# A change to a kernel

A Trainium2 kernel in raw Bass. Each change is traced through the code before it is run; then its result is given, and at the end why.

## The inputs

From the reference program:

~~~python
D_MODEL = 1024
BATCH = 1
SEQ = 512
DEPTH = 1
N_FOURIER_GROUPS = 4
FOURIER_GROUP_DIM = 128
FOURIER_WIDTH = N_FOURIER_GROUPS * FOURIER_GROUP_DIM
DIL_PATTERNS = ((128, 1), (512, 4), (2048, 16))
N_DIL_GROUPS = 3
HEADS_PER_DIL_GROUP = 4
DIL_HEAD_DIM = 64
DIL_HEADS = N_DIL_GROUPS * HEADS_PER_DIL_GROUP
DIL_WIDTH = DIL_HEADS * DIL_HEAD_DIM
DIL_OUT_WIDTH = HEADS_PER_DIL_GROUP * DIL_HEAD_DIM
MEM_LEN = 256
MEM_HEADS = 4
MEM_HEAD_DIM = 128
MEM_WIDTH = MEM_HEADS * MEM_HEAD_DIM
N_BRANCHES = 3
COL_A_END = FOURIER_WIDTH
COL_B_END = COL_A_END + 3 * DIL_WIDTH
COL_C_END = COL_B_END + MEM_WIDTH
COL_TOTAL = COL_C_END + N_BRANCHES * D_MODEL
REL_BUCKETS = 32
REL_MAX_DIST = 1024
PEER_HEADS = 8
PEER_KEYS = 128
PEER_EXPERTS = PEER_KEYS * PEER_KEYS
PEER_QUERY_DIM = 128
PEER_HALF = PEER_QUERY_DIM // 2
PEER_TOPK = 16
PEER_CHUNK = 128
ALPHA = (2.0 * DEPTH) ** 0.25
BETA = (8.0 * DEPTH) ** -0.25
LN_EPS = 1e-5
NEG_INF = -1e30
_drawn_inputs = setup_inputs
def setup_inputs(seed: int = 0) -> dict:
    key = jax.random.key(seed)
    ks = jax.random.split(key, 24)
    f32 = jnp.float32
    def nrm(k, shape, scale):
        return jax.random.normal(k, shape, f32) * scale
    return {
        "x": nrm(ks[0], (BATCH, SEQ, D_MODEL), 1.0),
        "mem": nrm(ks[1], (BATCH, MEM_LEN, D_MODEL), 1.0),
        "rel_bias": nrm(ks[2], (REL_BUCKETS, DIL_HEADS), 0.5),
        "ln0_g": 1.0 + nrm(ks[3], (D_MODEL,), 0.02),
        "ln0_b": nrm(ks[4], (D_MODEL,), 0.02),
        "w_in": nrm(ks[5], (DEPTH, D_MODEL, COL_TOTAL), D_MODEL ** -0.5),
        "b_in": nrm(ks[6], (DEPTH, COL_TOTAL), 0.02),
        "w_a": nrm(ks[7], (DEPTH, FOURIER_WIDTH, D_MODEL), FOURIER_WIDTH ** -0.5),
        "w_b": nrm(ks[8], (DEPTH, DIL_OUT_WIDTH, D_MODEL), DIL_OUT_WIDTH ** -0.5),
        "w_c": nrm(ks[9], (DEPTH, MEM_WIDTH, D_MODEL), MEM_WIDTH ** -0.5),
        "w_mem_kv": nrm(ks[10], (DEPTH, D_MODEL, 2 * MEM_WIDTH), D_MODEL ** -0.5),
        "w_o": nrm(ks[11], (DEPTH, D_MODEL, D_MODEL), BETA * D_MODEL ** -0.5),
        "ln1_g": 1.0 + nrm(ks[12], (DEPTH, D_MODEL), 0.02),
        "ln1_b": nrm(ks[13], (DEPTH, D_MODEL), 0.02),
        "w_pq": nrm(ks[14], (DEPTH, D_MODEL, PEER_HEADS * PEER_QUERY_DIM), D_MODEL ** -0.5),
        "sub_keys1": nrm(ks[15], (DEPTH, PEER_KEYS, PEER_HALF), PEER_HALF ** -0.5),
        "sub_keys2": nrm(ks[16], (DEPTH, PEER_KEYS, PEER_HALF), PEER_HALF ** -0.5),
        "u_tab": nrm(ks[17], (DEPTH, PEER_EXPERTS, D_MODEL), D_MODEL ** -0.5),
        "v_tab": nrm(ks[18], (DEPTH, PEER_EXPERTS, D_MODEL), BETA),
        "ln2_g": 1.0 + nrm(ks[19], (DEPTH, D_MODEL), 0.02),
        "ln2_b": nrm(ks[20], (DEPTH, D_MODEL), 0.02),
    }
def setup_inputs(seed=0):
    import zlib
    import numpy as np
    out = dict(_drawn_inputs(seed))
    spreads = {}
    factors = {'b_in': 3.191, 'ln2_g': 2.836, 'ln2_b': 2.949}
    for name, (base, spread) in spreads.items():
        noise = np.random.default_rng([zlib.crc32(name.encode()), seed]).standard_normal(out[name].shape)
        drawn = base * np.exp(spread * noise) if base else spread * noise
        out[name] = __import__('jax').numpy.asarray(drawn.astype(out[name].dtype))
    for name, factor in factors.items():
        out[name] = (out[name] * factor).astype(out[name].dtype)
    return out
~~~

## The kernel

This version passes the check below. Parts that the changes do not touch are left out, as marked.

~~~python
from contextlib import ExitStack
import math
import numpy as np
import concourse.bass as bass
from concourse import mybir
F32 = mybir.dt.float32
F32R = mybir.dt.float32r
F16 = mybir.dt.float16
U32 = mybir.dt.uint32
I32 = mybir.dt.int32
ALU = mybir.AluOpType
ACT = mybir.ActivationFunctionType
AX = mybir.AxisListType
P = 128
# ... lines 15 to 18 left out
GT = 2
GW = GT * P
# ... lines 21 to 28 left out
HD = 64
# ... lines 30 to 35 left out
ALPHA = 2.0 ** 0.25
EPS = 1e-5
RSQRT_GUESS = float(0x5F3759DF)
HEADS = 8
TOPK = 16
KEYS = 128
# ... lines 42 to 44 left out
GATHER = (0, 1)
DENSE = (2, 3)
DN = len(DENSE) * HEADS
GN = len(GATHER) * HEADS
STEPS = DN + GN
ROWS = 5
TAB_RING = 3
KEY_ROWS = KEYS
CHUNKS = 2
CW = KEYS // CHUNKS
BT = 8
BATCHES = GW // BT
LAG = TOPK + 9
PAIRS_IN = GN * TOPK + LAG
TOP_AT = 6
GATE_UP = 2.0 ** 15
# ... lines 61 to 69 stand in the diff
ZA, QK, VV, QC, GA = range(0, 2), range(2, 8), range(8, 11), range(11, 13), range(13, 25)
SPLIT = list(QK) + list(QC)
PAIRS = TILES * DIL_HEADS
BRANCH_ORDER = [(2 * jj + i, b) for jj in range(DK // 2) for b in range(3) for i in range(2)]
BRANCH_AT = {key: n for n, key in enumerate(BRANCH_ORDER)}
SIGS = 4
EARLY_GATES = 2
EARLY_NEXT = 8
def tail_pairs(n):
    if n < YO_UNITS:
        return max(0, YO_PAIRS * (n - FIRST_TOPS) // (YO_UNITS - 1 - FIRST_TOPS))
    return min(TAIL_PAIRS, YO_PAIRS + (n + 1 - YO_UNITS) // 2)
def chunk_pairs(c):
    return TAIL_PAIRS + TOP_PAIRS + REST_PAIRS + (X_PAIRS[0] + V_PAIRS[0] if c else 0)
def x_pairs(c, b):
    return chunk_pairs(c) + X_PAIRS[c] * b // BATCHES
def v_pairs(c, i):
    return x_pairs(c, BATCHES) + V_PAIRS[c] * i // CW
class Units:
    def __init__(self):
        self.index, self.bank, self.reader, self.ordinal, self.before = {}, {}, {}, {}, {}
        self.emptied = {"act": 0, "dve": 0}
        self.owner = [None] * BANKS
        self.turn = 0
    def add(self, key, reader, bank=None, width=1):
        if bank is None:
            bank, self.turn = self.turn, (self.turn + 1) % BANKS
        self.before[key] = {self.owner[b] for b in range(bank, bank + width)} - {None}
        for b in range(bank, bank + width):
            self.owner[b] = key
        self.index[key], self.bank[key], self.reader[key] = len(self.index), bank, reader
        self.emptied[reader] += 1
        self.ordinal[key] = self.emptied[reader]
# ... lines 103 to 114 left out
def query_units(g):
    out = [(("h1T", tile, q), "act") for tile in GROUPS[g] for q in range(2)]
    for n in range(HEADS):
# ... lines 118 to 120 left out
    return out + score_units(g, HEADS - 1)
def tail_units():
    first, second = gate_units(0), gate_units(1)
    return (first + out_units(0) + second[:EARLY_NEXT] + query_units(0) + second[EARLY_NEXT:] + out_units(1)
            + query_units(1))
def dense_units():
    out = []
    for e in range(CW):
# ... lines 129 to 136 stand in the diff
                out.append((("S", (c + 1) * CW + i), "act"))
    return out
def plan():
    u = Units()
    for m in range(2):
# ... lines 142 to 172 left out
    for i in range(PAIRS + 1):
        if i + 1 < PAIRS:
            u.add(("S0", i + 1), "act", bank=2 * ((i + 1) % 2), width=2)
        if i == PAIRS:
            for n, (key, reader) in enumerate(tail[:EARLY_GATES]):
                u.add(key, reader, bank=n)
        if i >= 1:
            u.add(("O", i - 1), "dve", bank=6 + i % 2)
        if i < PAIRS:
            u.add(("T0", i), "act", bank=4)
            u.add(("T1", i), "dve", bank=5)
# ... lines 184 to 195 stand in the diff
def chunk_of(key):
    what, g = key[0:2]
    if what == "h1T":
        return None
# ... lines 200 to 206 left out
def chunk_plan():
# ... lines 208 to 217 left out
    for key, _ in tail_units():
# ... lines 219 to 223 left out
    for i, (key, last) in enumerate(c):
        slot = i % RING if i < late else (i - late) % LATE_RING
        loads[slot] = loads.get(slot, 0) + 1
        out.append((key, last, slot, held.get(slot), 16 * loads[slot]))
        held[slot] = last
    return out, late
def build(nc, x, mem, rel_bias, ln0_g, ln0_b, w_in, b_in, w_a, w_b, w_c, w_mem_kv, w_o,
          ln1_g, ln1_b, w_pq, sub_keys1, sub_keys2, u_tab, v_tab, ln2_g, ln2_b,
# ... lines 232 to 237 stand in the diff
    units, (chunks, late) = plan(), chunk_plan()
    chunk_at = {c[0]: c for c in chunks}
    ctx = ExitStack()
    with ctx:
        def sb(name, shape, dt=F32):
            return ctx.enter_context(nc.sbuf_tensor(name, shape, dt))
        def sem(name):
            return ctx.enter_context(nc.semaphore(name))
# ... lines 246 to 255 left out
        def at(kb, size):
            return arena[:, kb * K:(kb + size) * K]
        h = at(0, 16).rearrange("p (r d) -> p r d", r=TILES)
        hT = at(16, 16).rearrange("p (k s) -> p k s", k=DK)
        gains = at(32, 8).rearrange("p (a d) -> p a d", a=2)
        slot01 = at(40, 16).rearrange("p (s k n) -> p s k n", s=2, k=DK)
        o_0 = at(56, 5).rearrange("p (k s) -> p k s", k=10)
        merged = at(66, 12).rearrange("p (k s) -> p k s", k=DK)
        sig = at(78, 6).rearrange("p (b s) -> p b s", b=SIGS)
        part = at(84, 3).rearrange("p (b s) -> p b s", b=2)
        qT = at(61, 3).rearrange("p (b s) -> p b s", b=2)
        scores = [at(170, 16).rearrange("p (s k) -> p s k", s=GN), at(88, 16).rearrange("p (s k) -> p s k", s=DN)]
        u_ring = at(104, 4 * ROWS).rearrange("p (j d) -> p j d", j=ROWS)
        v_ring = at(124, 4 * ROWS).rearrange("p (j d) -> p j d", j=ROWS)
        ut_ring = at(144, 4 * TAB_RING).rearrange("p (j k e) -> p j k e", j=TAB_RING, k=DK)
        vt_ring = at(156, 4 * TAB_RING).rearrange("p (j d) -> p j d", j=TAB_RING)
        acts = at(40, 64).rearrange("p (e t) -> p e t", e=CW)
# ... lines 273 to 281 stand in the diff
        kT = at(138, 4).rearrange("p (t s) -> p t s", t=4)
        vm = at(142, 4).rearrange("p (m n) -> p m n", m=2)
        v_sb = at(94, 12).rearrange("p (r n) -> p r n", r=TILES)
        B0 = DIL_HEADS * TABLES * P
        bias = arena[:, 66 * K:66 * K + B0].rearrange("p (h j m) -> p h j m", h=DIL_HEADS, j=TABLES)
        prob = at(84, 8).rearrange("p (b k) -> p b k", b=2)
        probT = at(178, 8).rearrange("p (b j q) -> p b j q", b=2, j=8)
        zaT = at(66, 8).rearrange("p (g s) -> p g s", g=4)
        pq = at(74, 16).rearrange("p (r g c) -> p r g c", r=TILES, g=4)
# ... lines 291 to 298 left out
        h_back = u_ring[:, 0:GT, :]
# ... lines 300 to 316 left out
        v12, i12 = sb("v12", [P, 2, TOPK]), sb("i12", [P, 2, TOPK], U32)
        best, pos = sb("best", [P, STEPS, TOPK]), sb("pos", [P, TOPK], U32)
        ab = sb("ab", [P, 2, TOPK], U32)
        iota_f, iota_u = sb("iota_f", [P, TOPK]), sb("iota_u", [P, TOPK], U32)
        iota_x = sb("iota_x", [P, KEYS, BT], F16)
        e12 = sb("e12", [P, 2, TOPK])
        keys_of = sb("keys_of", [P, 2, DN, TOPK])
        experts = sb("experts", [P, GN, TOPK], U32)
        neg_max = sb("neg_max", [P, STEPS])
        gate, gate_sum = sb("gate", [P, STEPS, TOPK]), sb("gate_sum", [P, STEPS])
        gate_inv = sb("gate_inv", [P, STEPS])
        dots, act, coef = sb("dots", [P, 2, TOPK]), sb("act", [P, 2, TOPK]), sb("coef", [P, 2, TOPK])
# ... lines 329 to 336 stand in the diff
        gain_in, ln2_in = sem("gain_in"), sem("ln2_in")
        onehot_in, mask_in, chan_in, fourier_in = sem("onehot_in"), sem("mask_in"), sem("chan_in"), sem("fourier_in")
        beta_out, beta_copied, bias_in = sem("beta_out"), sem("beta_copied"), sem("bias_in")
        ring_in = [sem(f"ring_in{j}") for j in range(RING)]
        full = sem("psum_full")
        emptied = {"act": sem("act_emptied"), "dve": sem("dve_emptied")}
        consts = sem("consts")
        split_ready = sem("split_ready")
        h0_ready, h1_ready = sem("h0_ready"), sem("h1_ready")
        nm_ready, exp_ready, prob_ready = sem("nm_ready"), sem("exp_ready"), sem("prob_ready")
        dve_step = sem("dve_step")
        u_landed = [sem(f"u_landed{j}") for j in range(ROWS)]
        v_landed = [sem(f"v_landed{j}") for j in range(ROWS)]
        u_used, v_used = sem("u_used"), sem("v_used")
        ut_landed = [sem(f"ut_landed{j}") for j in range(TAB_RING)]
        vt_landed = [sem(f"vt_landed{j}") for j in range(TAB_RING)]
        vt_used = sem("vt_used")
        expert_ready, best_ready, gate_ready = sem("expert_ready"), sem("best_ready"), sem("gate_ready")
# ... lines 355 to 361 stand in the diff
        def two_banks(key, lo, hi):
            b = units.bank[key]
            return ps[:, b:b + 2, :].rearrange("p a b -> p (a b)")[:, lo:hi]
        def wait_full(eng, key):
            eng.wait_ge(full, units.index[key] + 1)
        def wait_done(eng, key):
            eng.wait_ge(emptied[units.reader[key]], units.ordinal[key])
        def tokens(g):
            return slice(GROUPS[g][0] * P, GROUPS[g][0] * P + WIDTHS[g])
        def attended_of(r):
            return o[0] if r == 0 else o[1][:, :, (r - 1) * P:r * P]
        def query(g, n):
            return qT[:, (g * HEADS + n) % 2, 0:WIDTHS[g]]
# ... lines 375 to 388 left out
        def _(sp):
            row = lambda a: a.rearrange("(a n) -> a n", a=1).broadcast_to([P, D])
            sp.dma_start(mem_sb, mem[0].rearrange("(m p) d -> p m d", p=P)).then_inc(mem_in, 16)
            def load(i):
                key, _, slot, before, _ = chunks[i]
                what, n = key[0:2]
                if before is not None:
                    wait_full(sp, before)
# ... lines 397 to 402 left out
            for r in range(TILES):
                sp.dma_start(h[:, r, :], x_rows[r]).then_inc(x_in, 16)
            for i in range(1, 5):
                load(i)
            wait_full(sp, ("beta", 5))
            sp.dma_start(cos_t, c_cos.rearrange("(r p) s -> p r s", p=P)).then_inc(fourier_in, 16)
            sp.dma_start(sin_t, c_sin.rearrange("(r p) s -> p r s", p=P)).then_inc(fourier_in, 16)
            for i in range(5, 8):
                load(i)
            sp.wait_ge(beta_out, 16)
# ... lines 413 to 416 left out
            wait_full(sp, ("z", 2 * QK[-1] + 1))
            sp.wait_ge(beta_copied, 16)
# ... lines 419 to 424 left out
            wait_full(sp, ("Yo", 1, DK - 1, 2))
            def u_table(e):
                if e >= TAB_RING:
                    wait_full(sp, ("S", e - TAB_RING))
                sp.dma_start(ut_ring[:, e % TAB_RING], u_cols[e]).then_inc(ut_landed[e % TAB_RING], 16)
            def v_table(e):
                if e >= TAB_RING:
                    sp.wait_ge(vt_used, e - TAB_RING + 1)
                sp.dma_start(vt_ring[:, e % TAB_RING, :], v_tab[0, e * KEYS:(e + 1) * KEYS, :]
                             ).then_inc(vt_landed[e % TAB_RING], 16)
            for e in range(TAB_RING):
                u_table(e)
            sp.wait_ge(h1_ready, TILES)
            sp.dma_start(h_kept.rearrange("p (r d) -> p r d", r=GT), h[:, GT:TILES, :]).then_inc(h_out, 16)
# ... lines 439 to 452 stand in the diff
            for n, t in enumerate(GATHER):
                sp.wait_ge(out_ready, n + 1)
                sp.dma_start(out_rows[t], h[:, t, :]).then_inc(out_stored, 16)
            for n, t in enumerate(DENSE):
                sp.wait_ge(out_ready, GT + n + 1)
                sp.dma_start(out_rows[t], h_back[:, n, :]).then_inc(out_stored, 16)
            sp.wait_ge(out_stored, 16 * TILES)
        @block.gpsimd
        def _(pool):
# ... lines 462 to 464 left out
            nc.gpsimd.iota(iota_w, [[1, KEYS], [0, BT]], base=0, channel_multiplier=0).then_inc(consts, 1)
# ... lines 466 to 469 left out
            nc.gpsimd.tensor_copy(iota_x[:], iota_w).then_inc(consts, 1)
# ... lines 471 to 477 left out
            pool.dma_start(gains[:, 0, :], row(ln0_g).broadcast_to([P, D])).then_inc(gain_in, 16)
            pool.dma_start(gains[:, 1, :], row(ln0_b).broadcast_to([P, D])).then_inc(gain_in, 16)
            pool.dma_start(chan, c_chan).then_inc(chan_in, 16)
            v_lo = VV[0] * CHUNK
            pool.dma_start(v_bias, row(b_in[0, v_lo:v_lo + 768]).broadcast_to([P, 768])).then_inc(chan_in, 16)
# ... lines 483 to 485 left out
            pool.dma_start(gains[:, 0, :], row(ln1_g[0]).broadcast_to([P, D])).then_inc(gain_in, 16)
            pool.dma_start(gains[:, 1, :], row(ln1_b[0]).broadcast_to([P, D])).then_inc(gain_in, 16)
# ... lines 488 to 511 left out
        def _(pe):
# ... lines 513 to 519 left out
            def mm(dst, lhsT, rhs, start, stop):
                return nc.tensor.matmul(dst, lhsT, rhs, start=start, stop=stop, skip_group_check=True)
            def product(key, dst, pairs):
                begin(key)
                for n, (lhsT, rhs) in enumerate(pairs):
                    last = mm(dst, lhsT, rhs, n == 0, n == len(pairs) - 1)
                last.then_inc(full, 1)
            def transposes(key, srcs):
                begin(key)
                for n, src in enumerate(srcs):
                    last = nc.tensor.transpose(bank(key, n * P, (n + 1) * P), src, ident[:])
                last.then_inc(full, 1)
# ... lines 532 to 570 left out
            for r in range(TILES):
                for gg in range(2):
                    key = ("PQ", r, gg)
                    begin(key)
                    for g in range(2):
                        last = mm(bank(key, g * 256, (g + 1) * 256), zaT[:, 2 * gg + g, r * P:(r + 1) * P], chan,
                                  True, True)
                    last.then_inc(full, 1)
            wait_done(pe, ("PQ", TILES - 1, 1))
            pe.wait_ge(fourier_in, 32)
            for g in range(4):
                key = ("Y", g)
                begin(key)
                for lo, table, part_of in ((0, cos_t, pq[:, :, g, 0:P]), (EVEN, sin_t, pq[:, :, g, P:2 * P])):
                    for r in range(TILES):
                        last = mm(bank(key, lo, lo + table.shape[2]), part_of[:, r, :], table[:, r, :],
                                  r == 0, r == TILES - 1)
                last.then_inc(full, 1)
            def project_split(n):
                pe.wait_ge(split_ready, 2 * (1 + SPLIT.index(n // 2) + 1))
# ... lines 591 to 600 left out
            def raw_scores(i):
# ... lines 602 to 604 left out
                rows = slice(HD * (hd % 2), HD * (hd % 2) + HD)
                toks = slice(r * P, (r + 1) * P)
                mm(two_banks(key, 768, 1024), zT[:, 12 + hd, toks], kT[:, hd, :], True, True)
                mm(two_banks(key, 0, 512), zT[rows, hd // 2, toks], zT[rows, 6 + hd // 2, :], True, True)
                for g in (1, 2):
                    last = mm(two_banks(key, 384 + 128 * g, 512 + 128 * g), zT[rows, 2 * g + hd // 2, toks],
                              zT[rows, 6 + 2 * g + hd // 2, toks], True, True)
                last.then_inc(full, 1)
            def attended(i):
# ... lines 614 to 622 left out
                for m in range(2):
                    last = mm(bank(key, P, 2 * P), vm[:, m, hd * P:(hd + 1) * P], probT[:, i % 2, 6 + m, :],
                              m == 0, m == 1)
                last.then_inc(full, 1)
            def tail_unit(key):
# ... lines 628 to 657 left out
                elif what == "SC":
# ... lines 659 to 661 left out
                    for i, tile in enumerate(score_tiles(g)[half]):
                        r = tile - GROUPS[g][0]
                        last = mm(bank(key, i * 2 * KEYS, (i + 1) * 2 * KEYS), query(g, n)[:, r * P:(r + 1) * P],
                                  KK[:], True, True)
                    last.then_inc(full, 1)
# ... lines 667 to 692 left out
                        transposes((f"T{t}", i), [prob[:, i % 2, c * P:(c + 1) * P] for c in range(4 * t, 4 * t + 4)])
            wait_done(pe, ("O", PAIRS - 1))
            for key, _ in tail[EARLY_GATES:]:
                tail_unit(key)
            def table_dots(e):
# ... lines 698 to 716 stand in the diff
                        last = mm(y_ps[:, r, half * 512:(half + 1) * 512],
                                  acts[:, e % CW, r * P:(r + 1) * P],
                                  vt_ring[:, e % TAB_RING, half * 512:(half + 1) * 512], e == 0, e == KEYS - 1)
                last.then_inc(vt_used, 1)
            for e in range(CW):
                table_dots(e)
# ... lines 723 to 734 stand in the diff
                        table_dots((c + 1) * CW + i)
        @block.scalar
        def _(sca):
            done = emptied["act"]
            def take(key, dst, src, func=ACT.Copy, **kw):
                wait_full(sca, key)
                nc.scalar.activation(dst, src, func, **kw).then_inc(done, 1)
# ... lines 742 to 750 left out
            wait_done(sca, ("bT",))
            wait_done(sca, ("beta", 5))
# ... lines 753 to 760 left out
            def exps(i):
                sca.wait_ge(nm_ready, i + 1)
                if i >= 2:
                    wait_full(sca, ("T1", i - 2))
# ... lines 765 to 767 left out
                nc.scalar.activation(prob[:, i % 2, 768:1024], two_banks(key, 768, 1024), ACT.Exp, scale=SCALE_C,
                                     bias=nm[:, i % 2, 1:2], accum_out=sums[:, i % 2, 1:2]).then_inc(done, 1)
            exps(0)
            for i in range(PAIRS):
                if i + 1 < PAIRS:
                    exps(i + 1)
                if i >= 2:
                    wait_full(sca, ("O", i - 2))
                take(("T0", i), probT[:, i % 2, 0:4, :], quads(bank(("T0", i))))
            def tail_unit(key):
                what, g = key[0:2]
                if what == "G":
                    j, b = key[2:]
                    at_n = BRANCH_AT[j, b]
                    if at_n >= SIGS or g >= 1:
                        wait_done(sca, ("Yo", g - (at_n < SIGS)) + BRANCH_ORDER[at_n - SIGS])
# ... lines 784 to 788 left out
                elif what == "Q":
                    n = key[2]
                    if n >= 2:
                        wait_full(sca, score_units(g, n - 2)[-1][0])
                    elif g >= 1:
                        wait_full(sca, score_units(g - 1, HEADS - 2 + n)[-1][0])
# ... lines 795 to 802 left out
            def gates_of(s):
                sca.wait_ge(best_ready, s + 1)
                nc.scalar.activation(gate[:, s, :], best[:, s, :], ACT.Exp, bias=neg_max[:, s:s + 1],
                                     accum_out=gate_sum[:, s:s + 1]).then_inc(gate_ready, 1)
            def activate(s):
                sca.wait_ge(u_used, (s + 1) * TOPK)
                nc.scalar.activation(act[:, s % 2, :], dots[:, s % 2, :], ACT.Gelu).then_inc(act_ready, 1)
            def after_pairs(lo, hi):
                for p in range(lo, hi):
                    s, k = divmod(p, TOPK)
                    if k == TOPK - 1 and s < GN:
                        activate(s)
                    if k == TOP_AT and s + 2 < GN:
                        gates_of(s + 2)
            def table_acts(e):
# ... lines 818 to 823 stand in the diff
                    tail_unit(key)
                elif key[1] == 1:
                    if n == FIRST_TOPS:
                        for s in range(2):
                            gates_of(s)
                    if n >= FIRST_TOPS + 2:
                        after_pairs(tail_pairs(n - 3), tail_pairs(n - 2))
                    n += 1
            after_pairs(tail_pairs(n - 3), TAIL_PAIRS)
            top_pairs = lambda e: TAIL_PAIRS + min(TOP_PAIRS, e * TOP_PAIRS // 36)
            rest_pairs = lambda e: top_pairs(CW) + REST_PAIRS * max(0, e - 34) // (CW - 34)
            for e in range(CW):
                if e == EXP_AT:
                    sca.wait_ge(logits_ready, 1)
                    nc.scalar.activation(gate[:, GN:STEPS, :], gate[:, GN:STEPS, :], ACT.Exp).then_inc(exps_ready, 1)
                table_acts(e)
# ... lines 840 to 853 stand in the diff
            class Chain:
                def __init__(self, base):
                    self.base, self.n = base, 0
                def value(self):
                    return self.base + self.n
                def add(self, *ins):
                    for x in ins:
                        x.then_inc(dve_step, 1)
                        self.n += 1
                def wait(self):
                    dve.wait_ge(dve_step, self.value())
                def link(self, *ins):
                    self.add(*ins)
                    self.wait()
# ... lines 868 to 902 left out
            nc.vector.tensor_copy(KK[HD:P, P:2 * P], bank(("KK",), 0, P)[HD:P]).then_inc(done, 1)
            dve.wait_ge(mask_in, 16)
            for b in range(6):
# ... lines 906 to 908 left out
                nc.vector.scalar_tensor_tensor(out=beta[:, lo:hi], in0=bank(key, 0, hi - lo)[0:DIL_HEADS],
                                               scalar=1.0 / SCALE_B, in1=mask[:, lo:hi], op0=ALU.mult,
                                               op1=ALU.add).then_inc(done, 1)
# ... lines 912 to 914 left out
            def split_weights(n):
# ... lines 916 to 920 left out
                for i in range(2):
                    rows = slice(4 * i, 4 * i + 4)
# ... lines 923 to 926 left out
            for r in range(TILES):
                for gg in range(2):
                    key = ("PQ", r, gg)
                    wait_full(dve, key)
                    nc.vector.tensor_copy(pq[:, r, 2 * gg:2 * gg + 2, :], bank(key).rearrange("p (g c) -> p g c", g=2)
                                          ).then_inc(done, 1)
            dve.wait_ge(beta_out, 16)
            half = P // 2
            for g in range(4):
# ... lines 936 to 945 left out
                nc.vector.tensor_copy(tile_of(0)[:, 0:P:half], bank(key, ODD, EVEN)).then_inc(done, 1)
# ... lines 947 to 968 left out
            def normalise(i):
# ... lines 970 to 974 left out
                nc.vector.tensor_scalar(prob[:, i % 2, 768:1024], prob[:, i % 2, 768:1024], rinv[:, i % 2, 1:2],
                                        None, ALU.mult).then_inc(prob_ready, 1)
            def take_attended(i):
# ... lines 978 to 980 left out
                rows = slice(HD * (hd % 2), HD * (hd % 2) + HD)
                nc.vector.tensor_copy(attended_of(r)[rows, 4 + hd // 2, :], bank(key, 0, P)[rows])
                nc.vector.tensor_copy(attended_of(r)[:, 6 + hd, :], bank(key, P, 2 * P)).then_inc(done, 1)
# ... lines 984 to 986 left out
            for b in range(3):
                for r in range(TILES):
                    key = ("v", b, r)
                    wait_full(dve, key)
                    nc.vector.tensor_tensor(v_sb[:, r, b * CHUNK:(b + 1) * CHUNK], bank(key, 0, CHUNK),
                                            v_bias[:, b * CHUNK:(b + 1) * CHUNK], ALU.add).then_inc(done, 1)
                if b == 0:
                    normalise(0)
            for i in range(PAIRS + 1):
# ... lines 996 to 1001 left out
                if i < PAIRS:
# ... lines 1003 to 1005 left out
                    nc.vector.tensor_copy(probT[:, i % 2, 4:8, :], quads(bank(("T1", i)))).then_inc(done, 1)
            def tail_unit(key):
                what, g = key[0:2]
                wait_full(dve, key)
                if what == "Yo":
# ... lines 1011 to 1013 left out
                    into, gated = merged[:, j, 0:m], part[:, n % 2, 0:m]
                    if b == 0:
                        nc.vector.tensor_tensor(into, sig[:, n % SIGS, 0:m], bank(key, 0, m), ALU.mult
                                                ).then_inc(done, 1)
                    else:
                        c.link(nc.vector.tensor_tensor(gated, sig[:, n % SIGS, 0:m], bank(key, 0, m), ALU.mult))
                        wait_done(dve, ("Yo", g, j, b - 1))
                        nc.vector.tensor_tensor(into, into, gated, ALU.add).then_inc(done, 1)
                elif what == "WO":
# ... lines 1023 to 1025 left out
                    nc.vector.scalar_tensor_tensor(out=h[:, tile, cols], in0=h[:, tile, cols], scalar=ALPHA,
                                                   in1=bank(key, 0, CHUNK), op0=ALU.mult, op1=ALU.add
                                                   ).then_inc(done, 1)
                elif what == "ET":
# ... lines 1030 to 1035 left out
                    nc.vector.tensor_tensor(gateT[:, 1, cols], scaled[:, r, :], gateT[:, 0, cols], ALU.subtract
                                            ).then_inc(done, 1)
# ... lines 1038 to 1040 left out
            def top_halves(s):
                if s < GN:
                    wait_done(dve, ("SC", s // HEADS, s % HEADS, s // HEADS))
                else:
                    wait_done(dve, ("SC", 1, s % HEADS, 0))
                half = lambda t, x: t[:, x * KEYS:(x + 1) * KEYS]
                for r in range(2):
                    lo, hi = 8 * r, 8 * r + 8
                    src = score_of(s) if r == 0 else s12b
                    c.link(*[nc.vector.max(v12[:, x, lo:hi], half(src, x)) for x in range(2)])
                    c.add(*[nc.vector.max_index(i12[:, x, lo:hi], v12[:, x, lo:hi], half(src, x)) for x in range(2)])
                    if r == 0:
                        c.add(*[nc.vector.match_replace(half(s12b, x), v12[:, x, lo:hi], half(src, x), LOWEST)
                                for x in range(2)])
                    c.wait()
            def top_pairs(s):
                c.link(nc.vector.tensor_tensor(cand, v12[:, 0, :].unsqueeze(2).broadcast_to([P, TOPK, TOPK]),
                                               v12[:, 1, :].unsqueeze(1).broadcast_to([P, TOPK, TOPK]), ALU.add))
                flat = lambda t: t.rearrange("p a b -> p (a b)")
                for r in range(2):
                    lo, hi = 8 * r, 8 * r + 8
                    src = flat(cand if r == 0 else candb)
                    c.link(nc.vector.max(best[:, s, lo:hi], src))
                    c.add(nc.vector.max_index(pos[:, lo:hi], best[:, s, lo:hi], src))
                    if r == 0:
                        c.add(nc.vector.match_replace(flat(candb), best[:, s, lo:hi], src, LOWEST))
                    c.wait()
                if s < GN:
                    nc.vector.tensor_scalar(neg_max[:, s:s + 1], best[:, s, 0:1], -1.0, None, ALU.mult
                                            ).then_inc(best_ready, 1)
                c.link(nc.vector.tensor_scalar(ab[:, 0, :], pos[:], 4, None, ALU.logical_shift_right),
                       nc.vector.tensor_scalar(ab[:, 1, :], pos[:], TOPK - 1, None, ALU.bitwise_and))
                c.link(nc.vector.tensor_tensor(
                    pick.rearrange("p x k a -> p (x k) a"),
                    ab[:].rearrange("p x k -> p (x k)").unsqueeze(2).broadcast_to([P, 2 * TOPK, TOPK]),
                    iota_f[:].unsqueeze(1).broadcast_to([P, 2 * TOPK, TOPK]), ALU.is_equal))
                c.link(nc.vector.tensor_tensor(
                    pick, pick, i12[:].unsqueeze(2).broadcast_to([P, 2, TOPK, TOPK]), ALU.mult))
                if s >= GN:
                    c.add(nc.vector.tensor_reduce(keys_of[:, :, s - GN, :], pick, AX.X, ALU.add))
                else:
                    c.link(nc.vector.tensor_reduce(e12[:], pick, AX.X, ALU.add))
                    nc.vector.scalar_tensor_tensor(out=experts[:, s, :], in0=e12[:, 0, :], scalar=float(KEYS),
                                                   in1=e12[:, 1, :], op0=ALU.mult, op1=ALU.add
                                                   ).then_inc(expert_ready, 1)
            def logits():
                mine = slice(GN, STEPS)
                c.wait()
                nc.vector.tensor_tensor(gate[:, mine, :], best[:, mine, :],
                                        best[:, mine, 0:1].broadcast_to([P, DN, TOPK]), ALU.subtract
                                        ).then_inc(logits_ready, 1)
            def shares():
                mine = slice(GN, STEPS)
                dve.wait_ge(exps_ready, 1)
                c.link(nc.vector.tensor_reduce(gate_sum[:, mine], gate[:, mine, :], AX.X, ALU.add))
                c.link(nc.vector.reciprocal(gate_inv[:, mine], gate_sum[:, mine]))
# ... lines 1097 to 1119 stand in the diff
                    dve.wait_ge(act_ready, s - 1)
                dve.wait_ge(u_landed[n % ROWS], landed_at(n))
                row = u_ring[:, n % ROWS, :]
                nc.vector.tensor_tensor_reduce(row, row, h[:, GATHER[s // HEADS], :], 1.0, 0.0, ALU.mult, ALU.add,
                                               dots[:, s % 2, k:k + 1]).then_inc(u_used, 1)
            def coefficient(s):
                dve.wait_ge(gate_ready, s + 1)
                c.link(nc.vector.reciprocal(gate_inv[:, s:s + 1], gate_sum[:, s:s + 1]))
                dve.wait_ge(act_ready, s + 1)
                c.link(nc.vector.scalar_tensor_tensor(
                    out=coef[:, s % 2, :], in0=gate[:, s, :], scalar=gate_inv[:, s:s + 1],
                    in1=act[:, s % 2, :], op0=ALU.mult, op1=ALU.mult))
            def weigh(s, k):
# ... lines 1133 to 1136 left out
                if n % (HEADS * TOPK) == 0:
                    nc.vector.tensor_scalar(y_acc, row, by, None, ALU.mult).then_inc(v_used, 1)
# ... lines 1139 to 1142 left out
            def gathered_norm(i):
                t = GATHER[i]
                dve.wait_ge(v_used, (i + 1) * HEADS * TOPK)
                parts_of = h[:, t, :].rearrange("p (a b) -> p a b", a=DK)
                c.link(nc.vector.scalar_tensor_tensor(out=parts_of, in0=parts_of, scalar=ALPHA, in1=y_acc,
                                                      op0=ALU.mult, op1=ALU.add))
                layer_norm(h_tile, [t], c, ln2_in, 32, out_ready)
            def pairs(lo, hi):
                for p in range(lo, hi):
                    s, k = divmod(p, TOPK)
                    if s < GN:
                        dot(s, k)
                    n = p - LAG
                    if n == 0:
                        wait_full(dve, ("SC", 0, HEADS - 1, 0))
                    if n >= 0:
                        if n % TOPK == 0:
                            coefficient(n // TOPK)
                        weigh(*divmod(n, TOPK))
                    if s + 2 < GN:
                        if k == TOP_AT:
                            top_halves(s + 2)
# ... lines 1165 to 1179 stand in the diff
            first_norm(0)
            for n, key in enumerate([key for key in dve_tail if key[1] == 1]):
                tail_unit(key)
                if FIRST_TOPS - 4 < n <= FIRST_TOPS:
                    half = n - (FIRST_TOPS - 3)
                    (top_pairs if half % 2 else top_halves)(half // 2)
                pairs(tail_pairs(n - 1) if n else 0, tail_pairs(n))
            first_norm(1)
            for i in range(DN):
                top_halves(GN + i)
                top_pairs(GN + i)
                pairs(TAIL_PAIRS + TOP_PAIRS * i // DN, TAIL_PAIRS + TOP_PAIRS * (i + 1) // DN)
            logits()
            at = TAIL_PAIRS + TOP_PAIRS
            pairs(at, chunk_pairs(0))
# ... lines 1195 to 1214 stand in the diff
    n = np.abs(rel)
    nf = np.maximum(n, 1).astype(np.float32)
    large = exact + (np.log(nf / exact) / np.float32(math.log(1024 / exact)) * (half - exact)).astype(np.int32)
    return np.where(rel > 0, half, 0) + np.where(n < exact, n, np.minimum(large, half - 1))
# ... lines 1219 to 1265 left out
~~~

## The check

Each version is built for the chip and then run in the instruction-level simulator with its race detector on. The run must end, and the outputs must be finite and agree with the reference within bounds. A version can fail by a data race, a semaphore race, a deadlock, NaN or inf, wrong values, a read of memory that it has not written, or a refusal by the build. The simulator fills memory that was never written with NaN and refuses most reads of bytes that still belong to an earlier tile. The race detector takes semaphore waits and drains, with what follows from them, as order. Queue order serves between TensorE's matmuls and transposes, except in the row-tile case below; on another engine it does not order a compute instruction's write after an earlier compute instruction's read, whatever the distance. It also counts as data races, when nothing orders them, two engines on one PSUM bank and 32-partition quadrant, reads included; two matmuls from different row tiles of one tiling mode into one bank and quadrant; and two Pool instructions in which different Q7 cores both read or both write the same 16 partitions, the cores being counted from each operand's start partition. A wait on an engine's compute instruction covers its earlier compute instructions. Most reads of SBUF or PSUM bytes last written under another tensor's name are refused, padding included.

## Change 1, to the kernel above

~~~diff
--- before.py
+++ after.py
@@ -61,9 +61,12 @@
 ACT_LAG = 2
 YO_PAIRS, TAIL_PAIRS = 36, 40
 TOP_PAIRS = 8
-REST_PAIRS = 42
-X_PAIRS = (4, 4)
-V_PAIRS = (118, PAIRS_IN - TAIL_PAIRS - TOP_PAIRS - REST_PAIRS - sum(X_PAIRS) - 118)
+REST_PAIRS = 34
+X_PAIRS = (4, 0)
+V_PAIRS = (108, PAIRS_IN - TAIL_PAIRS - TOP_PAIRS - REST_PAIRS - sum(X_PAIRS) - 108)
+KEPT = 2 * BT
+GRP = 8
+GATED_LAG = 4
 FIRST_TOPS = 6
 YO_UNITS = 24
 HELD, EXP_AT = 48, 40
@@ -129,8 +132,8 @@
         out.append((("S", e), "act"))
         if e == CW - 4:
             out += [(("ET", r), "dve") for r in range(GT)]
+    out += [(("X", b), "dve") for b in range(BATCHES)]
     for c in range(CHUNKS):
-        out += [(("X", c, b), "dve") for b in range(BATCHES)]
         for i in range(CW):
             out.append((("V", c * CW + i), None))
             if c + 1 < CHUNKS:
@@ -184,12 +187,11 @@
     u.turn = EARLY_GATES
     for key, reader in tail[EARLY_GATES:]:
         u.add(key, reader)
-    u.before["y"] = {u.owner[b] for b in range(2, 6)} - {None}
     for key, reader in dense_units():
         if key[0] == "S":
             u.add(key, reader, bank=key[1] % 2)
         elif key[0] == "X":
-            u.add(key, reader, bank=6 + key[2] % 2)
+            u.add(key, reader, bank=2 + 2 * (key[1] % 3), width=2)
         elif key[0] == "ET":
             u.add(key, reader, bank=6 + key[1])
     return u
@@ -232,6 +234,7 @@
           c_onehot, c_mask, c_chan, c_cos, c_sin, u_cols, out):
     beta_dram = nc.dram_tensor("beta_rows", [DIL_HEADS * TABLES, DELTAS], F32).ap()
     beta_copies = nc.dram_tensor("beta_copies", [DIL_HEADS * TABLES, P, DELTAS], F32).ap()
+    gates_kept = nc.dram_tensor("gates_kept", [GW // KEPT, P, CW, KEPT], F32).ap()
     h_kept = nc.dram_tensor("h_kept", [P, GT * D], F32).ap()
     tile_rows = lambda t: t[0].rearrange("(m r) d -> r m d", r=TILES)
     x_rows, out_rows = tile_rows(x), tile_rows(out)
@@ -273,9 +276,10 @@
         y_acc = hT[:, :, 0:P]
         onehots = arena[:, 8 * K:16 * K].bitcast(F16)
         hot2 = onehots[:, 0:2 * BT * KEYS].rearrange("p (b e t) -> p b e t", b=2, t=BT)
-        hot1 = onehots[:, 2 * BT * KEYS:2 * BT * KEYS + BT * CW].rearrange("p (e t) -> p e t", t=BT)
-        hot_at = 2 * BT * KEYS + BT * CW
-        hotg_0 = onehots[:, hot_at:hot_at + 2 * BT * CW].rearrange("p (i e t) -> p i e t", i=2, t=BT)
+        hotg = [t.rearrange("p (i e t) -> p i e t", i=2, t=BT)
+                for t in (onehots[:, 2 * BT * KEYS:4 * BT * KEYS], vt_ring[:, TAB_RING - 1, :].bitcast(F16))]
+        kept = at(170, 8).rearrange("p (j e t) -> p j e t", j=2, t=KEPT)
+        gates_back = [t.rearrange("p (q e t) -> p q e t", e=GRP, t=KEPT) for t in (at(8, 8), at(170, 8))]
         slot23 = at(162, 16).rearrange("p (s k n) -> p s k n", s=2, k=DK)
         o_1 = at(146, 15).rearrange("p (k s) -> p k s", k=10)
         zT = at(106, 32).rearrange("p (t s) -> p t s", t=16)
@@ -329,8 +333,7 @@
         keyT = sb("keyT", [P, 2, GW], F16)
         gateT = at(168, 2).bitcast(F16)[:, 0:2 * GW].rearrange("p (i t) -> p i t", i=2)
         scaled = early[:, 256:512].rearrange("p (i t) -> p i t", i=2)
-        hotg_1 = sb("hotg_1", [P, 2, CW, BT], F16)
-        hotg = [hotg_0, hotg_1[:]]
+        hot1 = sb("hot1", [P, KEYS, BT], F16)
         ps = ctx.enter_context(nc.psum_tensor("ps", [P, BANKS, 512], F32))
         y_ps = ps[:, 2:6, :].rearrange("p (r a) b -> p r (a b)", r=GT)
         x_in, mem_in, small_in = sem("x_in"), sem("mem_in"), sem("small_in")
@@ -355,7 +358,9 @@
         logits_ready, exps_ready = sem("logits_ready"), sem("exps_ready")
         shares_ready, hot_ready = sem("shares_ready"), sem("hot_ready")
         act_ready = sem("act_ready")
-        h_out, h_in = sem("h_out"), sem("h_in")
+        spilled, gates_out = sem("spilled"), sem("gates_out")
+        gates_landed, regated = [sem(f"gates_landed{j}") for j in range(2)], sem("regated")
+        h_out, h_in, h_scaled = sem("h_out"), sem("h_in"), sem("h_scaled")
         out_ready, out_stored = sem("out_ready"), sem("out_stored")
         def bank(key, lo=0, hi=512):
             return ps[:, units.bank[key], lo:hi]
@@ -439,14 +444,30 @@
             sp.dma_start(gains[:, 0, :], row(ln2_g[0])).then_inc(ln2_in, 16)
             sp.dma_start(gains[:, 1, :], row(ln2_b[0])).then_inc(ln2_in, 16)
             wait_full(sp, ("Q", 1, HEADS - 1))
-            for e in range(TAB_RING):
+            for e in range(TAB_RING - 1):
                 v_table(e)
             for e in range(TAB_RING, CW + TAB_RING):
                 u_table(e)
+            for q in range(GW // KEPT):
+                sp.wait_ge(spilled, (q + 1) * KEPT // BT)
+                sp.dma_start(gates_kept[q], kept[:, q % 2]).then_inc(gates_out, 16)
+            wait_full(sp, ("X", BATCHES - 1))
+            v_table(TAB_RING - 1)
+            def gates_in(j):
+                if j >= 2:
+                    sp.wait_ge(regated, j - 1)
+                sp.dma_start(gates_back[j % 2].rearrange("p q e t -> p q (e t)"),
+                             gates_kept[:, :, j * GRP:(j + 1) * GRP, :].rearrange("q p e t -> p q (e t)")
+                             ).then_inc(gates_landed[j % 2], 16)
+            sp.wait_ge(gates_out, 16 * (GW // KEPT))
             for e in range(TAB_RING, KEYS):
                 v_table(e)
                 if CW + e < KEYS:
                     u_table(CW + e)
+                if e < 2 + TAB_RING:
+                    gates_in(e - TAB_RING)
+                elif e % GRP == GRP - 1 and 2 * GRP < e < CW + 2:
+                    gates_in(e // GRP)
             sp.wait_ge(u_used, GN * TOPK)
             sp.wait_ge(h_out, 16)
             sp.dma_start(h_back, h_kept.rearrange("p (r d) -> p r d", r=GT)).then_inc(h_in, 16)
@@ -698,19 +719,23 @@
                 key = ("S", e)
                 pe.wait_ge(ut_landed[e % TAB_RING], 16 * (e // TAB_RING + 1))
                 product(key, bank(key, 0, GW), [(ut_ring[:, e % TAB_RING, k, :], hT[:, k, GW:2 * GW]) for k in range(DK)])
-            def scatter(c, b):
-                key = ("X", c, b)
-                n = c * BATCHES + b
-                pe.wait_ge(hot_ready, n + 1)
+            def scatter(b):
+                key = ("X", b)
+                pe.wait_ge(hot_ready, b + 1)
                 begin(key)
+                if b >= 3:
+                    pe.wait_ge(spilled, b - 2)
                 for t in range(BT):
+                    into = ps[:, units.bank[key] + t // 4, t % 4:4 * KEYS:4]
                     for i in range(2):
-                        last = mm(bank(key)[:, t:BT * CW:BT], hot2[:, n % 2, :, t], hotg[n % 2][:, i, :, t],
-                                  i == 0, i == 1)
+                        last = mm(into, hot2[:, b % 2, :, t], hotg[b % 2][:, i, :, t], i == 0, i == 1)
                 last.then_inc(full, 1)
             def table_sums(e):
-                if e % CW == 0:
-                    wait_done(pe, ("X", e // CW, BATCHES - 1))
+                if e == 0:
+                    wait_done(pe, ("X", BATCHES - 1))
+                    pe.wait_ge(spilled, BATCHES)
+                if e >= CW and e % GRP == 0:
+                    pe.wait_ge(regated, (e - CW) // GRP + 1)
                 pe.wait_ge(vt_landed[e % TAB_RING], 16 * (e // TAB_RING + 1))
                 for r in range(GT):
                     for half in range(2):
@@ -723,12 +748,9 @@
                 if e == CW - 4:
                     for r in range(GT):
                         tail_unit(("ET", r))
+            for b in range(BATCHES):
+                scatter(b)
             for c in range(CHUNKS):
-                for b in range(BATCHES):
-                    scatter(c, b)
-                if c == 0:
-                    for key in sorted(units.before["y"], key=lambda k: units.index[k]):
-                        wait_done(pe, key)
                 for i in range(CW):
                     table_sums(c * CW + i)
                     if c + 1 < CHUNKS:
@@ -818,6 +840,15 @@
                 if e >= CW:
                     sca.wait_ge(vt_used, e - CW + 1)
                 take(("S", e), acts[:, e % CW, :], bank(("S", e), 0, GW), ACT.Gelu)
+            def spill(b):
+                key, (q, i) = ("X", b), divmod(b, KEPT // BT)
+                wait_done(sca, key)
+                if q >= 2:
+                    sca.wait_ge(gates_out, 16 * (q - 1))
+                bk = units.bank[key]
+                nc.scalar.activation(kept[:, q % 2, :, i * BT:(i + 1) * BT].rearrange("p e (k t) -> p k e t", k=2),
+                                     ps[:, bk:bk + 2, 4 * CW:8 * CW].rearrange("p k (e t) -> p k e t", t=4),
+                                     ACT.Copy).then_inc(spilled, 1)
             tail, n = tail_units(), 0
             for key, reader in tail:
                 if reader == "act":
@@ -840,14 +871,17 @@
                 after_pairs(top_pairs(e), top_pairs(e + 1))
                 after_pairs(rest_pairs(e), rest_pairs(e + 1))
             after_pairs(rest_pairs(CW), chunk_pairs(0))
+            for b in range(BATCHES):
+                spill(b)
+                after_pairs(x_pairs(0, b), x_pairs(0, b + 1))
             for c in range(CHUNKS):
-                for b in range(BATCHES):
-                    after_pairs(x_pairs(c, b), x_pairs(c, b + 1))
                 for i in range(CW):
                     if c + 1 < CHUNKS:
                         table_acts((c + 1) * CW + i)
                     after_pairs(v_pairs(c, max(0, i - ACT_LAG)), v_pairs(c, max(0, i + 1 - ACT_LAG)))
                 after_pairs(v_pairs(c, CW - ACT_LAG), v_pairs(c, CW))
+            sca.wait_ge(h_in, 16)
+            nc.scalar.activation(h_back, h_back, ACT.Copy, scale=ALPHA).then_inc(h_scaled, 1)
         @block.vector
         def _(dve):
             done = emptied["dve"]
@@ -1097,23 +1131,21 @@
                 nc.vector.tensor_tensor(gate[:, mine, :], gate[:, mine, :],
                                         gate_inv[:, mine].unsqueeze(2).broadcast_to([P, DN, TOPK]), ALU.mult
                                         ).then_inc(shares_ready, 1)
-            def one_hots(k, b):
-                n = k * BATCHES + b
-                if n >= 2:
-                    wait_full(dve, ("X", (n - 2) // BATCHES, (n - 2) % BATCHES))
-                elif n == 0:
+            def one_hots(b):
+                if b >= 2:
+                    wait_full(dve, ("X", b - 2))
+                elif b == 0:
                     wait_done(dve, ("ET", GT - 1))
                     dve.wait_ge(h_out, 16)
-                if n >= 1:
-                    dve.wait_ge(hot_ready, n)
+                if b >= 1:
+                    dve.wait_ge(hot_ready, b)
                 toks = slice(b * BT, (b + 1) * BT)
-                rows = slice(k * CW, (k + 1) * CW)
-                wide = lambda t, m: t[:, toks].unsqueeze(1).broadcast_to([P, m, BT])
-                c.link(nc.vector.tensor_tensor(hot1, iota_x[:, rows, :], wide(keyT[:, 0, :], CW), ALU.is_equal))
-                nc.vector.tensor_tensor(hot2[:, n % 2], iota_x[:], wide(keyT[:, 1, :], KEYS), ALU.is_equal)
+                wide = lambda t: t[:, toks].unsqueeze(1).broadcast_to([P, KEYS, BT])
+                c.link(nc.vector.tensor_tensor(hot1[:], iota_x[:], wide(keyT[:, 0, :]), ALU.is_equal))
+                nc.vector.tensor_tensor(hot2[:, b % 2], iota_x[:], wide(keyT[:, 1, :]), ALU.is_equal)
                 nc.vector.tensor_tensor(
-                    hotg[n % 2], hot1.unsqueeze(1).broadcast_to([P, 2, CW, BT]),
-                    gateT[:, :, toks].unsqueeze(2).broadcast_to([P, 2, CW, BT]), ALU.mult).then_inc(hot_ready, 1)
+                    hotg[b % 2], hot1[:].unsqueeze(1).broadcast_to([P, 2, KEYS, BT]),
+                    gateT[:, :, toks].unsqueeze(2).broadcast_to([P, 2, KEYS, BT]), ALU.mult).then_inc(hot_ready, 1)
             def dot(s, k):
                 n = s * TOPK + k
                 if k == 0 and s >= 2:
@@ -1165,15 +1197,20 @@
                             top_pairs(s + 2)
                     if n + 1 == HEADS * TOPK:
                         gathered_norm(0)
-            def take_spread(k, b):
-                key = ("X", k, b)
+            def take_spread(b):
+                key = ("X", b)
                 wait_full(dve, key)
                 if b == 0:
-                    wait_done(dve, ("S", k * CW + CW - 1))
-                mine = acts[:, :, b * BT:(b + 1) * BT]
-                nc.vector.scalar_tensor_tensor(out=mine, in0=bank(key).rearrange("p (e t) -> p e t", t=BT),
-                                               scalar=1.0 / GATE_UP, in1=mine, op0=ALU.mult, op1=ALU.mult
-                                        ).then_inc(done, 1)
+                    wait_done(dve, ("S", CW - 1))
+                mine = acts[:, :, b * BT:(b + 1) * BT].rearrange("p e (k t) -> p k e t", k=2)
+                bk = units.bank[key]
+                nc.vector.tensor_tensor(mine, ps[:, bk:bk + 2, 0:4 * CW].rearrange("p k (e t) -> p k e t", t=4),
+                                        mine, ALU.mult).then_inc(done, 1)
+            def regate(j):
+                wait_done(dve, ("S", CW + (j + 1) * GRP - 1))
+                dve.wait_ge(gates_landed[j % 2], 16 * (j // 2 + 1))
+                mine = acts[:, j * GRP:(j + 1) * GRP, :].rearrange("p e (q t) -> p q e t", t=KEPT)
+                nc.vector.tensor_tensor(mine, mine, gates_back[j % 2], ALU.mult).then_inc(regated, 1)
             dve_tail = [key for key, reader in tail_units() if reader == "dve"]
             for key in [key for key in dve_tail if key[1] == 0]:
                 tail_unit(key)
@@ -1195,20 +1232,24 @@
             shares()
             for r in range(GT):
                 tail_unit(("ET", r))
-            for k in range(CHUNKS):
-                one_hots(k, 0)
-                for b in range(BATCHES):
-                    if b + 1 < BATCHES:
-                        one_hots(k, b + 1)
-                    take_spread(k, b)
-                    pairs(x_pairs(k, b), x_pairs(k, b + 1))
-                pairs(v_pairs(k, 0), v_pairs(k, CW))
+            one_hots(0)
+            for b in range(BATCHES):
+                if b + 1 < BATCHES:
+                    one_hots(b + 1)
+                take_spread(b)
+                pairs(x_pairs(0, b), x_pairs(0, b + 1))
+            for i in range(CW + GATED_LAG):
+                if i < CW:
+                    pairs(v_pairs(0, i), v_pairs(0, i + 1))
+                if i >= GRP - 1 + GATED_LAG and (i - GATED_LAG) % GRP == GRP - 1:
+                    regate((i - GATED_LAG) // GRP)
+            pairs(v_pairs(1, 0), v_pairs(1, CW))
             gathered_norm(1)
             dve.wait_ge(vt_used, KEYS)
-            dve.wait_ge(h_in, 16)
+            dve.wait_ge(h_scaled, 1)
             for r in range(GT):
-                c.link(nc.vector.scalar_tensor_tensor(out=h_back[:, r, :], in0=h_back[:, r, :], scalar=ALPHA,
-                                                      in1=y_ps[:, r, :], op0=ALU.mult, op1=ALU.add))
+                c.link(nc.vector.scalar_tensor_tensor(out=h_back[:, r, :], in0=y_ps[:, r, :], scalar=1.0 / GATE_UP,
+                                                      in1=h_back[:, r, :], op0=ALU.mult, op1=ALU.add))
             layer_norm(lambda r: h_back[:, r - GT, :], list(DENSE), c, ln2_in, 32, out_ready)
 def t5_bucket(rel):
     half, exact = BUCKETS // 2, BUCKETS // 4
~~~

### Trace

1. The hunks, in order.
 - Constants: REST_PAIRS 42→34, X_PAIRS (4, 0), V_PAIRS (108, rest); KEPT=16, GRP=8, GATED_LAG=4 are new.
 - `dense_units`/`plan`: eight X units, banks `2 + 2*(b % 3)`, width 2; the "y" before-set is dropped.
 - New DRAM `gates_kept`; `hotg` takes 8 KiB of `onehots` and the last `vt_ring` slot; `kept` is `at(170, 8)`; `gates_back` is `at(8, 8)` and `at(170, 8)`; `hot1` becomes its own tensor.
 - Semaphores `spilled`, `gates_out`, `gates_landed[2]`, `regated`, `h_scaled` are added.
 - SP stores `kept`, reloads groups, and delays the last v-table slot.
 - PE: `scatter(b)` and the waits in `table_sums`.
 - ACT: `spill` and the scaling of `h_back`.
 - DVE: `one_hots`, `take_spread`, `regate`, the loop order and the final add.

2. Shapes. `kept` has 2·64·16 = 2048 floats, 8 KiB. Each `gates_back` has 16·8·16 = 2048 floats, 8 KiB. `hotg` has 2·128·8 = 2048 fp16, 4 KiB; together with 4 KiB of `hot2` (2·128·8 fp16) the first one fills 8 to 16 KiB exactly, and the second fills one `vt_ring` slot. `hot1` is 2 KiB, as `hotg_1` was. All sizes agree.

3. PSUM for X. `into = ps[:, bank + t // 4, t % 4:4 * KEYS:4]` gives 128 columns of one bank, so each matmul stays within 512 fp32. Could one token's start flag spoil another? The two matmuls of a token run back to back, and only `has_written` bits are cleared, not data, as the Trainium skill's PSUM page states. Earlier tokens are finished, so they survive. b=0 uses banks 2,3; b=1 uses 4,5; b=2 uses 6,7, with the ET units in `before`; b=3 returns to 2,3.

4. Two readers share a bank pair: DVE takes columns 0 to 255, ACT columns 256 to 511. Do they collide? `spill` begins with `wait_done(sca, key)`, which needs `take_spread(b)` finished. For reuse, `scatter(3)` has `pe.wait_ge(spilled, 1)`, and b=7 has `spilled >= 5`, covering X 4, the previous owner. `table_sums(0)` waits X 7 and `spilled >= 8`. Closed. ACT and DVE may read PSUM, and both write fp32 SBUF.

5. One-hots. `one_hots(b)` waits `wait_full X b-2` before reusing `hot2[b%2]` and `hotg[b%2]`. `hot1` is rewritten only after `hot_ready >= b`, which completes its previous reader. The last V slot is free of table data because SP preloads only e=0,1 and issues `v_table(2)` after `wait_full(sp, ("X", 7))`. Closed.

6. Reload. Chunk-1 gates land after all stores: `gates_out >= 256`. Group 0 goes to 8–16 KiB, free after X 7; group 1 to the old `kept`. Group 2 is requested at e=23 and waits `regated >= 1`. `regate(0)` runs at i=11 and waits S 71; that ACT waits `vt_used >= 8`, reached without `regated`, which PE first needs at e=64. The last group is requested at e=63, after `vt_used` 61, and waits `regated >= 6`. `regate(5)` runs at i=51 and waits S 111. No cycle is seen.

7. `kept` reuse. `spill(4)` (q=2) waits `gates_out >= 16`. Stores 0 and 1 can both be in flight then, on one semaphore. The Trainium skill's DMA page says completion on a queue is not FIFO, so partial increments of both stores, or store 1 alone, can meet 16. That is a possible semaphore race; whether it is reported depends on how the detector treats one queue's increments.

8. Who else owns 170–178 KiB? `scores = [at(170, 16)...` with `s=GN` gives 16 rows of 256 floats, one KiB each, so slots 0 to 7 lie exactly under `kept`. Are all scores in those slots consumed before the spills? `top_halves(s)` reads `score_of(s)`. The definition is left out, but eight slots hold eight distinct heads of the gather tiles, so at least one has s ≥ 7 under any one-to-one mapping.

9. When does `top_halves(7)` run? In `pairs`, `k == TOP_AT` runs `top_halves(s + 2)`; s+2=7 means s=5, k=6, p = 5·16+6 = 86. `chunk_pairs(0)` = 40+8+34 = 82. The X loop runs p = 82 to 85, as `x_pairs(0, 8)` = 86 is exclusive. So p=86 belongs to the first trip of the V loop, `pairs(v_pairs(0, 0), v_pairs(0, 1))` = 86 to 87. With the old REST_PAIRS the first V loop and X loop would have started later, at 90. Now `top_halves(7)` follows `take_spread(7)` in DVE program order.

10. Does some wait order the spills and that read? `spill(2)` waits X 2 done, which DVE reaches at about p=82; it writes all e of `kept[1]`, 174–178 KiB, including slot 7. `spill(6)` rewrites it. ACT's `gates_of(7)`, which would wait for the selection, comes only after the spill loop in `after_pairs`. So the write is not held behind the read.

11. In the other direction, DVE's last wait before p=86 that brings any spill order is `wait_full X 7`, which through `spilled >= 5` covers only spills 0 to 4. `top_halves(7)` itself waits only the SC unit, long done. `spill(6)` and `spill(7)` write slot 7 with nothing ordering them against the read. Slot 7 is therefore both overwritten early by `spill(2)` and raced by `spill(6)`. DVE's dots at p=86 wait `u_landed`, which brings no ACT spill order.

12. The bytes keep the name of the arena, so no refusal by name arises; the values would also be gates in place of scores, giving wrong experts.

13. Remaining: `h_scaled` follows `h_in`, and DVE waits on it before the final add. The 1/GATE_UP factor moves to that add. `h_back` has no other writer between. Closed.

14. Weighing: the unordered ACT write of `kept` against the DVE read of score slot 7 holds on every schedule. The shared `gates_out` is a possible rival, and wrong values would follow the same fault. The forecast is a data race in SBUF.

Verdict before the run: it fails with a data race (chance of passing: 6 in 100).

### Result

The version failed with a semaphore race.

~~~text
SemaphoreRace: Activation (I-8450) waits for semaphore $155 gates_out >= 16, which can be met by SP (I-363) (incremented it to 16) and also by SP (I-365) (incremented it to 32): on hardware the wait may pass after either.
~~~

## Trying a fix

Step 7 found it: stores I-363 and I-365 both raise gates_out, so I-8450's wait for 16 names neither. Each kept half needs its own semaphore. Steps 8 to 11 hold too: REST_PAIRS must carry pair 86 ahead of the first spill into likely score slot 7.

~~~diff
--- before.py
+++ after.py
@@ -62,5 +62,5 @@
 YO_PAIRS, TAIL_PAIRS = 36, 40
 TOP_PAIRS = 8
-REST_PAIRS = 34
+REST_PAIRS = 39
 X_PAIRS = (4, 0)
 V_PAIRS = (108, PAIRS_IN - TAIL_PAIRS - TOP_PAIRS - REST_PAIRS - sum(X_PAIRS) - 108)
@@ -359,5 +359,5 @@
         shares_ready, hot_ready = sem("shares_ready"), sem("hot_ready")
         act_ready = sem("act_ready")
-        spilled, gates_out = sem("spilled"), sem("gates_out")
+        spilled, gates_out = sem("spilled"), [sem(f"gates_out{j}") for j in range(2)]
         gates_landed, regated = [sem(f"gates_landed{j}") for j in range(2)], sem("regated")
         h_out, h_in, h_scaled = sem("h_out"), sem("h_in"), sem("h_scaled")
@@ -451,5 +451,5 @@
             for q in range(GW // KEPT):
                 sp.wait_ge(spilled, (q + 1) * KEPT // BT)
-                sp.dma_start(gates_kept[q], kept[:, q % 2]).then_inc(gates_out, 16)
+                sp.dma_start(gates_kept[q], kept[:, q % 2]).then_inc(gates_out[q % 2], 16)
             wait_full(sp, ("X", BATCHES - 1))
             v_table(TAB_RING - 1)
@@ -460,5 +460,6 @@
                              gates_kept[:, :, j * GRP:(j + 1) * GRP, :].rearrange("q p e t -> p q (e t)")
                              ).then_inc(gates_landed[j % 2], 16)
-            sp.wait_ge(gates_out, 16 * (GW // KEPT))
+            for j in range(2):
+                sp.wait_ge(gates_out[j], 16 * (GW // KEPT // 2))
             for e in range(TAB_RING, KEYS):
                 v_table(e)
@@ -845,5 +846,5 @@
                 wait_done(sca, key)
                 if q >= 2:
-                    sca.wait_ge(gates_out, 16 * (q - 1))
+                    sca.wait_ge(gates_out[q % 2], 16 * (q // 2))
                 bk = units.bank[key]
                 nc.scalar.activation(kept[:, q % 2, :, i * BT:(i + 1) * BT].rearrange("p e (k t) -> p k e t", k=2),
~~~

Store q on its half's semaphore is issued only after the spills that waited for store q-2, so each count has one source; sixteen stores end at 128 per half. REST_PAIRS 39 makes chunk_pairs(0) 87, so the selection at pair 86 precedes every take_spread and hence every spill. The pair total stays 281. Risks are one more semaphore, a different layout of score_of, and an alias in left-out lines; none looks likely. Chance of passing: 82 in 100.

The patched version passed the check.

The pass shows the check satisfied with both edits together; neither was tested alone, and the patched version was not run on a chip. The split of `gates_out` cures the reported fault. `REST_PAIRS = 39` takes back five of the eight pairs moved behind the X loop; moving just `top_halves(7)` ahead of the X loop might keep them. Its need rests on a guess at `score_of`. "Steps 8 to 11 hold too" is too wide: the wait in step 11 is X 31.

## Why change 1 failed

The rule is the check's, for DMAs on one semaphore: an increment that a wait does not count must be ordered after the wait, or after the increments that the wait counts. Store 1's increment is ordered neither after `spill(4)`'s wait nor after store 0's. Before the change there was no `kept` and no store of it, so nothing could be mistaken.

A chip would be harmed too. The Trainium skill's DMA page says that engines finish independently, so two DMAs on one semaphore can fill a count early. `spill(4)` could then overwrite `kept[:, 0]` under store 0's read.

The trace in hindsight. Step 7 reached the pair and the reason, then left it as "a possible semaphore race", and step 14 called it a "possible rival". The check's own text lists a semaphore race among the failures.

Step 1 says that `hotg` takes 8 KiB of `onehots`; its first buffer takes 4 KiB and `hot2` the other 4, as step 2 has it. Step 1's "eight X units" is false: `BATCHES = GW // BT` is 256 / 8 = 32. So `wait_full X 7` should be X 31, and `scatter(31)` waits for `spilled` at 29. That orders spills 0 to 28, so the ones left unordered in `kept[:, 1]` are 30 and 31, not 6 and 7. The same slip gives `spilled >= 8` in step 4, which is 32, and `x_pairs(0, 8)` and `take_spread(7)` in step 9, which are `x_pairs(0, 32)` and `take_spread(31)`. Step 9's 90 is the old start of the X loop alone; the old V loop began at 94. The 256 in step 6 was right.

The second fault, score slot 7 under `kept`, follows from the printed lines if slots follow s; `score_of` is left out and no run showed the fault. `spill(2)` and `spill(3)` overwrite the slot first.

To carry over. When a change stores by DMA from buffer slots that are used again, check whether two stores can be in flight on one semaphore at the moment a wait for the first one's count is reached. If they can, the wait does not show which store landed.
